# Rescheduling of the dense-phase coefficient products and their hi/lo splits on the Vector and Scalar engines

A Trainium2 kernel in raw Bass, reviewed for correctness before it was run.

## The reference

~~~python
import jax
import jax.numpy as jnp
from jax import lax
import numpy as np
D_MODEL = 1024
BATCH = 1
SEQ = 1024
DEPTH = 1
MIX_WIDTH = D_MODEL
GLA_WIDTH = MIX_WIDTH // 2
POOL_WIDTH = MIX_WIDTH - GLA_WIDTH
GLA_HEADS = 4
GLA_DV = GLA_WIDTH // GLA_HEADS
GLA_DK = GLA_DV // 2
GLA_KEY_WIDTH = GLA_HEADS * GLA_DK
GLA_GATE_RANK = 16
GLA_TAU = 16.0
GLA_CHUNK = 64
POOL_WINDOWS = (2, 4, 8, 16)
POOL_GROUPS = len(POOL_WINDOWS)
POOL_GROUP_WIDTH = POOL_WIDTH // POOL_GROUPS
PEER_HEADS = 8
PEER_NKEYS = 128
PEER_EXPERTS = PEER_NKEYS * PEER_NKEYS
PEER_QDIM = 256
PEER_HALF = PEER_QDIM // 2
PEER_TOPK = 16
PEER_TOKEN_BLOCK = 128
N_MOD = 6
EPS = 1e-6
IN_SIZES = (GLA_KEY_WIDTH, GLA_KEY_WIDTH, GLA_WIDTH, GLA_WIDTH, GLA_GATE_RANK, GLA_GATE_RANK, POOL_WIDTH)
IN_COLS = sum(IN_SIZES)
IN_SPLITS = tuple(int(s) for s in np.cumsum(IN_SIZES)[:-1])
kernel_name = "hybrid_gla_pool_peer_encoder_layer"
def rmsnorm(x, g):
    xf = x.astype(jnp.float32)
    y = xf * lax.rsqrt(jnp.mean(xf * xf, axis=-1, keepdims=True) + EPS)
    return (y * g.astype(jnp.float32)).astype(x.dtype)
def gla_chunked(q, k, v, log_a, strict):
    B, H, S, dk = q.shape
    dv = v.shape[-1]
    C = GLA_CHUNK
    n = S // C
    qc = q.reshape(B, H, n, C, dk).astype(jnp.float32)
    kc = k.reshape(B, H, n, C, dk).astype(jnp.float32)
    vc = v.reshape(B, H, n, C, dv).astype(jnp.float32)
    b = jnp.cumsum(log_a.reshape(B, H, n, C, dk), axis=3)
    b_last = b[:, :, :, -1:, :]
    q_dec = qc * jnp.exp(b)
    k_inv = kc * jnp.exp(-b)
    k_end = kc * jnp.exp(b_last - b)
    scores = jnp.einsum('bhnid,bhnjd->bhnij', q_dec, k_inv)
    mask = jnp.tril(jnp.ones((C, C), dtype=bool), k=-1 if strict else 0)
    scores = jnp.where(mask, scores, 0.0)
    o_intra = jnp.einsum('bhnij,bhnjv->bhniv', scores, vc)
    u = jnp.einsum('bhnjd,bhnjv->bhndv', k_end, vc)
    gamma = jnp.exp(b_last[:, :, :, 0, :])
    def step(state, inp):
        g_n, u_n = inp
        return g_n[..., None] * state + u_n, state
    init = jnp.zeros((B, H, dk, dv), jnp.float32)
    _, s_prev = lax.scan(step, init, (jnp.moveaxis(gamma, 2, 0), jnp.moveaxis(u, 2, 0)))
    s_prev = jnp.moveaxis(s_prev, 0, 2)
    o_inter = jnp.einsum('bhnid,bhndv->bhniv', q_dec, s_prev)
    return (o_intra + o_inter).reshape(B, H, S, dv)
def gla_group(q, k, v, r, af, ab, w_af, b_af, w_ab, b_ab, g_head):
    B, S, _ = q.shape
    def heads(t, d):
        return t.reshape(B, S, GLA_HEADS, d).transpose(0, 2, 1, 3)
    qh = heads(q, GLA_DK) * (GLA_DK ** -0.5)
    kh = heads(k, GLA_DK)
    vh = heads(v, GLA_DV)
    log_af = jax.nn.log_sigmoid((af @ w_af + b_af).astype(jnp.float32)) / GLA_TAU
    log_ab = jax.nn.log_sigmoid((ab @ w_ab + b_ab).astype(jnp.float32)) / GLA_TAU
    o_f = gla_chunked(qh, kh, vh, heads(log_af, GLA_DK), strict=False)
    o_b = jnp.flip(gla_chunked(jnp.flip(qh, 2), jnp.flip(kh, 2), jnp.flip(vh, 2),
                               jnp.flip(heads(log_ab, GLA_DK), 2), strict=True), 2)
    o = jnp.transpose(o_f + o_b, (0, 2, 1, 3)).astype(q.dtype)
    o = rmsnorm(o, g_head.reshape(GLA_HEADS, GLA_DV)).reshape(B, S, GLA_WIDTH)
    return o * jax.nn.silu(r)
def pool_group(p, w_pool, pool_scale):
    B, S, W = p.shape
    pf = p.astype(jnp.float32)
    cs = jnp.concatenate([jnp.zeros((B, 1, W), jnp.float32), jnp.cumsum(pf, axis=1)], axis=1)
    pos = jnp.arange(S)
    outs = []
    for gi, w in enumerate(POOL_WINDOWS):
        sl = slice(gi * POOL_GROUP_WIDTH, (gi + 1) * POOL_GROUP_WIDTH)
        lo = jnp.clip(pos - w // 2, 0, S)
        hi = jnp.clip(pos + w // 2, 0, S)
        seg = cs[:, :, sl]
        total = seg[:, hi] - seg[:, lo]
        count = (hi - lo).astype(jnp.float32)[None, :, None]
        outs.append(total / count - pf[:, :, sl])
    pooled = jnp.stack(outs, axis=2).astype(p.dtype)
    y = jnp.einsum('bsgc,gcd->bsgd', pooled, w_pool)
    return y.reshape(B, S, POOL_WIDTH) * pool_scale
def peer_ffn(h, w_q, sub_keys, u_tab, v_tab):
    B, S, D = h.shape
    T = B * S
    K = PEER_TOPK
    ht = h.reshape(T, D)
    q = (ht @ w_q).reshape(T, PEER_HEADS, 2, PEER_HALF)
    s = jnp.einsum('thpd,hpnd->thpn', q, sub_keys).astype(jnp.float32)
    vals, idx = lax.top_k(s, K)
    cand = vals[:, :, 0, :, None] + vals[:, :, 1, None, :]
    top_s, top_pos = lax.top_k(cand.reshape(T, PEER_HEADS, K * K), K)
    i1 = jnp.take_along_axis(idx[:, :, 0], top_pos // K, axis=-1)
    i2 = jnp.take_along_axis(idx[:, :, 1], top_pos % K, axis=-1)
    experts = (i1 * PEER_NKEYS + i2).reshape(T, PEER_HEADS * K)
    gates = jax.nn.softmax(top_s, axis=-1).reshape(T, PEER_HEADS * K)
    nb = T // PEER_TOKEN_BLOCK
    def block(args):
        xb, eb, gb = args
        a = jax.nn.gelu(jnp.einsum('td,ted->te', xb, u_tab[eb]), approximate=False)
        coeff = (gb * a.astype(jnp.float32)).astype(xb.dtype)
        return jnp.einsum('te,ted->td', coeff, v_tab[eb])
    y = lax.map(block, (ht.reshape(nb, PEER_TOKEN_BLOCK, D),
                        experts.reshape(nb, PEER_TOKEN_BLOCK, PEER_HEADS * K),
                        gates.reshape(nb, PEER_TOKEN_BLOCK, PEER_HEADS * K)))
    return y.reshape(B, S, D)
def setup_inputs(seed: int = 0) -> dict:
    key = jax.random.key(seed)
    ks = jax.random.split(key, 24)
    L, D = DEPTH, D_MODEL
    f32 = jnp.float32
    def nrm(k, shape, scale):
        return jax.random.normal(k, shape, f32) * scale
    def gain(k, shape):
        return 1.0 + 0.01 * jax.random.normal(k, shape, f32)
    return {
        "x": jax.random.normal(ks[0], (BATCH, SEQ, D), f32),
        "c": jax.random.normal(ks[1], (BATCH, D), f32),
        "w_mod": nrm(ks[2], (L, D, N_MOD * D), 0.5 * D ** -0.5),
        "b_mod": nrm(ks[3], (L, N_MOD * D), 0.01),
        "g_pre_mix": gain(ks[4], (L, D)),
        "g_post_mix": gain(ks[5], (L, D)),
        "w_in": nrm(ks[6], (L, D, IN_COLS), D ** -0.5),
        "w_alpha_f": nrm(ks[7], (L, GLA_GATE_RANK, GLA_KEY_WIDTH), GLA_GATE_RANK ** -0.5),
        "b_alpha_f": nrm(ks[8], (L, GLA_KEY_WIDTH), 0.01),
        "w_alpha_b": nrm(ks[9], (L, GLA_GATE_RANK, GLA_KEY_WIDTH), GLA_GATE_RANK ** -0.5),
        "b_alpha_b": nrm(ks[10], (L, GLA_KEY_WIDTH), 0.01),
        "g_gla_head": gain(ks[11], (L, GLA_WIDTH)),
        "w_pool": nrm(ks[12], (L, POOL_GROUPS, POOL_GROUP_WIDTH, POOL_GROUP_WIDTH), POOL_GROUP_WIDTH ** -0.5),
        "pool_scale": gain(ks[13], (L, POOL_WIDTH)),
        "w_out": nrm(ks[14], (L, MIX_WIDTH, D), MIX_WIDTH ** -0.5),
        "g_pre_ffn": gain(ks[15], (L, D)),
        "g_post_ffn": gain(ks[16], (L, D)),
        "w_peer_q": nrm(ks[17], (L, D, PEER_HEADS * PEER_QDIM), D ** -0.5),
        "peer_sub_keys": nrm(ks[18], (L, PEER_HEADS, 2, PEER_NKEYS, PEER_HALF), PEER_HALF ** -0.5),
        "peer_u": nrm(ks[19], (L, PEER_EXPERTS, D), D ** -0.5),
        "peer_v": nrm(ks[20], (L, PEER_EXPERTS, D), PEER_HEADS ** -0.5),
    }
def reference(x, c, w_mod, b_mod, g_pre_mix, g_post_mix, w_in, w_alpha_f, b_alpha_f, w_alpha_b, b_alpha_b,
              g_gla_head, w_pool, pool_scale, w_out, g_pre_ffn, g_post_ffn, w_peer_q, peer_sub_keys,
              peer_u, peer_v):
    cond = jax.nn.silu(c)
    for l in range(DEPTH):
        mod = cond @ w_mod[l] + b_mod[l]
        sh1, sc1, gt1, sh2, sc2, gt2 = [m[:, None, :] for m in jnp.split(mod, N_MOD, axis=-1)]
        h = rmsnorm(x, g_pre_mix[l]) * (1 + sc1) + sh1
        z = h @ w_in[l]
        q, k, v, r, af, ab, p = jnp.split(z, IN_SPLITS, axis=-1)
        o_gla = gla_group(q, k, v, r, af, ab, w_alpha_f[l], b_alpha_f[l], w_alpha_b[l], b_alpha_b[l],
                          g_gla_head[l])
        o_pool = pool_group(p, w_pool[l], pool_scale[l])
        mix = jnp.concatenate([o_gla.astype(x.dtype), o_pool.astype(x.dtype)], axis=-1) @ w_out[l]
        x = x + gt1 * rmsnorm(mix, g_post_mix[l])
        h2 = rmsnorm(x, g_pre_ffn[l]) * (1 + sc2) + sh2
        y = peer_ffn(h2, w_peer_q[l], peer_sub_keys[l], peer_u[l], peer_v[l])
        x = x + gt2 * rmsnorm(y, g_post_ffn[l])
    return x
_drawn_inputs = setup_inputs
def setup_inputs(seed=0):
    import zlib
    import numpy as np
    out = dict(_drawn_inputs(seed))
    spreads = {}
    factors = {'g_pre_mix': 2.835,
     'g_post_mix': 3.119,
     'b_alpha_f': 7.443,
     'b_alpha_b': 6.528,
     'g_gla_head': 4.303,
     'pool_scale': 3.539,
     'g_post_ffn': 8.0}
    for name, (base, spread) in spreads.items():
        noise = np.random.default_rng([zlib.crc32(name.encode()), seed]).standard_normal(out[name].shape)
        drawn = base * np.exp(spread * noise) if base else spread * noise
        out[name] = jnp.asarray(drawn.astype(out[name].dtype))
    for name, factor in factors.items():
        out[name] = (out[name] * factor).astype(out[name].dtype)
    return out
~~~

## The kernel before

This version passed the check below.

Parts that the change does not touch are left out, as marked.

~~~python
from contextlib import ExitStack
import numpy as np
import concourse.bass as bass
from concourse import mybir
F32 = mybir.dt.float32
F32R = mybir.dt.float32r
U32 = mybir.dt.uint32
ALU = mybir.AluOpType
ACT = mybir.ActivationFunctionType
AX = mybir.AxisListType.X
P = 128
D = 1024
S = 1024
KC = D // P
TT = S // P
HALF = 512
N_MOD = 6
EPS = 1e-6
GLA_HEADS, GLA_DK, GLA_DV = 4, 64, 128
PAIRS = GLA_HEADS // 2
CHUNK = 64
NCHUNK = S // CHUNK
TAU = 16.0
RANK = 16
WINDOWS = (2, 4, 8, 16)
PAD = WINDOWS[-1] // 2
HEADS, NKEYS, TOPK = 8, 128, 16
QTILES = 2 * HEADS
LOWEST = -3.0e38
N = NKEYS
CHOSEN = HEADS * TOPK
CAND = TOPK + (TOPK - 1) * TOPK // 2
EARLY = 3
GATHERED = 4
LATE = TT - EARLY
DENSE = TT - GATHERED
DTOK = DENSE * P
HEAD_TILES = EARLY
STAGES = 4
RAWS, SPLITS, GELUS, ACTS, ROWS = 4, 3, 3, 4, 7
TURN = 8
ROUND = 6
TOPK_STAGES = 13
PAIRS_OF_HEADS = HEADS // 2
TOPK_ORDER = (1, 2, 3, 4, 0)
TOPK_TILES = TT - HEAD_TILES
HEADS_STAGES = ((0, 1), (2, 3), (4, 5, 6), (7, 8, 9), (10, 11), (12,))
HEADS_LAST = len(HEADS_STAGES)
STEP_STAGES = ((0, 1), (2,), (3,), (4, 5), (6, 7), (8, 9), (10,), (11,), (12,))
PAIR_STEPS = len(STEP_STAGES)
SOFTMAX_AT = PAIRS_OF_HEADS * PAIR_STEPS
TOPK_FROM, TOPK_PERIOD = 7, 40
BATCH = 8
GTOK = 2 * BATCH
GROUP = 8
GATE_BATCHES = P // BATCH
GATE_STEPS = GATE_BATCHES + 1
GATES_FROM, GATES_EVERY = 46, 3
GATES_BEFORE = lambda m: len([s for s in range(DENSE * GATE_STEPS) if s % GATE_STEPS and GATES_FROM + GATES_EVERY * s < m])
EARLY_BATCHES, EARLY_BLOCKS = GATES_BEFORE(N + 2), (GATES_BEFORE(N) + 1) // 2
DENSE_FROM = GATES_FROM + GATES_EVERY * (DENSE * GATE_STEPS - 1) + 3
DENSE_ORDER = (2, 3, 0, 1)
GATE_PIECES = 2
POOL_ADDS = 2
ROWS_FROM, PICKS, BEATS = 133, 4, 4
ROW_EVERY = (5 / 12, 7 / 12)
PICKS_FROM, PICKS_AHEAD = N + 0.75, 12
LEAD = (1.5, 2.5)
VECS = [("b_mod", N_MOD * KC), ("g_pre_mix", KC), ("g_post_mix", KC), ("b_alpha_f", PAIRS),
        ("b_alpha_b", PAIRS), ("g_gla_head", GLA_HEADS), ("pool_scale", 4), ("g_pre_ffn", KC), ("g_post_ffn", KC)]
VCOL = {}
for _name, _n in VECS:
    VCOL[_name] = (sum(n for _, n in VCOL.values()), _n)
NVEC = sum(n for _, n in VECS)
MOD_TILES = N_MOD * KC
MOD_FIRST = 2 * KC
MOD_AT, MOD_GROUP = (3, 4, 5, 7, 8, 10, 11), 5
QKRP = 12
EXP_AT, SCAN_AT, SCANS_BY = (3, 6), (6, 9), 9
QUERY_TILES = (1, 2)
XN_GROUPS = ((0, 1, 2), (3, 4, 5), (6, 7))
# ... lines 82 to 85 left out
def tile_product(pe, acc, w_hi, w_lo, a_hi, a_lo, halves=(0, 1), chunks=range(KC)):
    for k in chunks:
        wh, wl = w_hi[:, k * P:(k + 1) * P], w_lo[:, k * P:(k + 1) * P]
        for w, a, first, last in ((wh, a_hi, k == 0, False), (wh, a_lo, False, False), (wl, a_hi, False, k == KC - 1)):
            for half in halves:
                cols = slice(half * HALF, (half + 1) * HALF)
                done = pe.matmul(acc[:, cols], w, a[:, k, cols], start=first, stop=last)
    return done
class Layer:
    def __init__(self, nc, t_in, out):
        self.nc, self.i, self.out = nc, t_in, out
def layer(nc, t_in, out):
    g = Layer(nc, t_in, out)
    with ExitStack() as ctx:
        def sem(name):
            return ctx.enter_context(nc.semaphore(name))
        def small(name, shape, dt=F32):
            return ctx.enter_context(nc.sbuf_tensor(name, shape, dt))
        g.sem = sem
        g.x1_d = nc.dram_tensor("x1_d", (TT, P, D), F32, kind="Internal").ap()
        g.s_d = nc.dram_tensor("s_d", (TOPK_TILES, HEADS // 2, P, 2, 2, NKEYS), F32, kind="Internal").ap()
        g.act_early = nc.dram_tensor("act_early", (NKEYS, P, EARLY * P), F32, kind="Internal").ap()
        g.act_late = nc.dram_tensor("act_late", (NKEYS, P, LATE * P), F32, kind="Internal").ap()
        g.gate_d = nc.dram_tensor("gate_d", (DTOK // GTOK, P, NKEYS, GTOK), F32, kind="Internal").ap()
        g.gate_rows_d = nc.dram_tensor("gate_rows_d", (1, 2 * D), F32, kind="Internal").ap()
# ... lines 111 to 133 left out
        with nc.psum_tensor("mix0", [P, D], F32) as mix0, nc.psum_tensor("mix1", [P, D], F32) as mix1:
# ... lines 135 to 139 left out
def modulation(g):
# ... lines 141 to 151 left out
    def sem(name):
        g.early_sems.append(g.early.enter_context(nc.semaphore(name)))
# ... lines 154 to 168 left out
    g.acc = [g.banks.enter_context(nc.psum_tensor(f"acc{n}", [P, S], F32)) for n in range(2)]
    tp = [g.banks.enter_context(nc.psum_tensor(f"turn{n}", [P, S], F32)) for n in range(2)]
# ... lines 171 to 191 left out
    def scalar(act):
        act.wait_ge(c_in, 16)
        act.activation(g.silu_row[:], g.silu_row[:], ACT.Silu).then_inc(silu_ready, 1)
        squares = 0
        for n, tiles in enumerate(XN_GROUPS):
            for t in tiles[1:]:
                act.wait_ge(x_in[t], 16)
                if squares:
# ... lines 200 to 204 left out
            act.wait_ge(eps_ready, 1)
            cols = slice(tiles[0], tiles[-1] + 1)
            act.activation(g.rstd[:, cols], g.ssq[:, cols], ACT.Sqrt, scale=1.0 / D, bias=g.eps[:]).then_inc(root_ready, 1)
        act.wait_ge(g.w_raw_in[0], 16)
# ... lines 209 to 220 left out
    def vector(dve):
# ... lines 222 to 242 left out
        def normalize(n):
            tiles = XN_GROUPS[n]
            cols = slice(tiles[0], tiles[-1] + 1)
            dve.wait_ge(root_ready, n + 1)
            dve.reciprocal(g.rstd[:, cols], g.rstd[:, cols]).then_inc(rstd_ready, 1)
            dve.wait_ge(rstd_ready, n + 1)
            for t in tiles:
                last = dve.tensor_scalar(x[:, t, :], x[:, t, :], g.rstd[:, t:t + 1], None, ALU.mult)
            last.then_inc(xn_ready, 1)
# ... lines 252 to 275 left out
    def tensor(pe):
        starts = {tiles[0]: n for n, tiles in enumerate(XN_GROUPS)}
        def turn(k):
            if k >= 2:
                pe.wait_ge(hf_ready, k - 1)
                pe.wait_ge(a_hi_ready, k - 1)
            for t in range(TT):
                if k == 0 and t in starts:
                    pe.wait_ge(xn_ready, starts[t] + 1)
                last = pe.transpose(tp[k % 2][:, t * P:(t + 1) * P], x[:, t, k * P:(k + 1) * P], g.ident)
# ... lines 286 to 301 left out
def projections(g):
# ... lines 303 to 328 left out
    POOL_AT = {1: 0, 3: 1, 4: 2, 6: 3}
# ... lines 330 to 333 left out
    VP = KC * HALF // D
# ... lines 335 to 337 left out
    with g.banks, nc.Block() as block:
# ... lines 339 to 343 left out
        def _(sp):
            modulate_sync(sp)
            late = i["w_mod"].rearrange("n p d -> p n d")
            def load_columns(r):
                first, count = mod_group(r)
                sp.dma_start(w_mod[:, 0:count, :], late[:, first:first + count, :]).then_inc(w_mod_in, 16)
            sp.dma_start(w_alpha[:], i["w_alpha"]).then_inc(w_alpha_in, 16)
            sp.wait_ge(g.a_lo_ready, KC)
            load_columns(0)
            sp.dma_start(reset, i["reset"]).then_inc(reset_in, 16)
            for n in range(2, QKRP + 1 + VP):
                if n + 2 < QKRP + 1 + VP:
                    sp.wait_ge(lo_ready, n + 1)
                    sp.dma_start(raw[n % 2][:], weight_tile(i, n + 2)).then_inc(raw_in[n % 2], 16)
                if n in MOD_AT and n != MOD_AT[-1]:
                    sp.wait_ge(mod_done, MOD_AT.index(n) + 1)
                    load_columns(MOD_AT.index(n) + 1)
# ... lines 361 to 422 left out
        def _(dve):
# ... lines 424 to 427 left out
            def mod_columns(r):
                dve.wait_ge(w_mod_in, (r + 1) * 16)
                first, count = mod_group(r)
                for s in range(count):
                    last = mod_column(g, dve, first + s, w_mod[:, s, :])
                last.then_inc(mod_done, 1)
            def logit(d, pair):
# ... lines 435 to 506 left out
        def _(pe):
# ... lines 508 to 518 left out
            def logit(d, pair):
                if d == 0 and pair == 0:
                    pe.wait_ge(w_alpha_in, 16)
                    pe.wait_ge(tile_out, 1)
# ... lines 523 to 550 left out
END_ORDER = (1, 0)
def attention(g):
# ... lines 553 to 581 left out
    with ExitStack() as banks:
        bank = lambda name: banks.enter_context(nc.psum_tensor(name, [P, 4, P], F32))
        sps = banks.enter_context(nc.psum_tensor("sps", [P, 2, 2, 4, P], F32))
# ... lines 585 to 599 left out
        def _(pe):
# ... lines 601 to 636 left out
            for m in range(TT * PAIRS):
# ... lines 638 to 640 left out
                pe.wait_ge(sc_out, m + 1)
                if pair == 0 and t >= 2:
                    pe.wait_ge(o_out, t - 1)
                if m == 0:
# ... lines 645 to 660 left out
        def _(dve):
# ... lines 662 to 698 left out
            for m in range(TT * PAIRS):
# ... lines 700 to 705 left out
                last.then_inc(sc_out, 1)
                if m > 2 and m % PAIRS == 1:
                    invert(m // PAIRS - 1)
            invert(TT - 1)
# ... lines 710 to 760 left out
MIX_ORDER = (4, 5, 6, 7, 0, 1, 2, 3)
WO_SLOTS, WO_AHEAD = 6, 4
def mix_out(g):
# ... lines 764 to 782 left out
    with ExitStack() as banks:
        otp = [banks.enter_context(nc.psum_tensor(f"otp{n}", [P, KC, P], F32)) for n in range(2)]
# ... lines 785 to 892 left out
        def _(pe):
            def turn_head(h):
# ... lines 895 to 898 left out
                last.then_inc(ot_ps, 1)
            def part(t, n, first, final):
                k = MIX_ORDER[n]
                cols = slice(t * P, (t + 1) * P)
                for m, w, start, stop in ((m_hi, wo_hi, first, False), (m_hi, wo_lo, False, False), (m_lo, wo_hi, False, final)):
                    for half in range(2):
                        out = slice(half * HALF, (half + 1) * HALF)
# ... lines 906 to 919 left out
            for n, t in order:
                k = MIX_ORDER[n]
                if t == 0 and n + 1 in (2, 3):
                    turn_head(n + 1)
                if t == 0:
# ... lines 925 to 927 left out
                    else:
                        pe.wait_ge(pooled_lo, n + 1)
                last = part(t, n, n == 0, n == KC - 1)
                if n == KC - 1:
                    last.then_inc(mixed, 1)
            for t in range(2, TT):
                pe.wait_ge(x1_ready, t - 1)
                for n in range(KC):
                    last = part(t, n, n == 0, n == KC - 1)
                last.then_inc(mixed, 1)
                transpose_xn(t - 2)
# ... lines 939 to 1046 left out
def chosen_rows(g, dve, s, chosen):
    dve.scalar_tensor_tensor(g.eidx[:, s, :].rearrange("p (h k) -> p h k", k=TOPK), chosen[:, :, :, 1], float(NKEYS),
                             chosen[:, :, :, 0], ALU.mult, ALU.add)
    dve.drain()
    return dve.tensor_scalar(g.aidx[:, s, :], g.eidx[:, s, :], float((EARLY if s < EARLY else LATE) * P),
                             g.token_col[:, s:s + 1], ALU.mult, ALU.add)
def token_numbers(g, dve):
    dve.scalar_tensor_tensor(g.match[:].rearrange("p a b -> p (a b)")[:, 0:P], g.ident, 1.0, g.iota, ALU.mult, ALU.mult,
                             accum_out=g.token_col[:, 0:1])
    dve.drain()
    for s in range(1, GATHERED):
        dve.tensor_scalar(g.token_col[:, s:s + 1], g.token_col[:, 0:1], float(s % EARLY * P), None, ALU.add)
def topk_turn(m):
    x, at = divmod(m - TOPK_FROM, TOPK_PERIOD)
    return (x, at) if m >= TOPK_FROM and x < TOPK_TILES else (None, None)
def gate_turn(m):
    step, odd = divmod(m - GATES_FROM, GATES_EVERY)
    if m < GATES_FROM or odd or step >= DENSE * GATE_STEPS:
        return None, None
    x, at = divmod(step, GATE_STEPS)
    return x, at - 1
def gate_batch(m):
    x, batch = gate_turn(m)
    return None if x is None or batch < 0 else x * GATE_BATCHES + batch
def onehot_buffer(b):
    return 0 if b < EARLY_BATCHES else 1
def gate_buffer(b):
    block = b // 2
    return block % 2 if block < EARLY_BLOCKS else 2
def gate_stores(s, block):
    return len([n for n in range(block) if gate_buffer(2 * n) == s])
def key_step(m):
    x, batch = gate_turn(m)
    if m < 2 or (x is not None and (batch < 0 or gate_batch(m) == 0)):
        return None
    return m < N, None if x is None else onehot_buffer(gate_batch(m))
def key_rounds(first):
    whole = lambda m: [key_step(n) for n in range(m, m + ROUND)]
    if first + ROUND > 2 * N or None in whole(first):
        return 0
    return next(n for n in range(1, 2 * N) if first + (n + 1) * ROUND > 2 * N or whole(first + n * ROUND) != whole(first))
def rows_by(m):
    if m < ROWS_FROM:
        return 0
    late = 2 * N - 1
    rows = 12 * (min(m, late) - ROWS_FROM + 1) // 5
    return min(GATHERED * CHOSEN, rows + max(0, m - late) * 12 // 7)
def row_issue(e):
    key_rows = rows_by(2 * N - 1)
    if e < key_rows:
        return ROWS_FROM + e * ROW_EVERY[0] - LEAD[0]
    return max(row_issue(key_rows - 1), 2 * N + (e - key_rows) * ROW_EVERY[1] - LEAD[1])
def picks_by(e):
    return min(GATHERED * CHOSEN, PICKS_AHEAD + e + 1) if e >= 0 else 0
def last_row_at(s):
    return next(m for m in range(3 * N) if rows_by(m) >= (s + 1) * CHOSEN)
def expert_buffers(g):
    nc, sem = g.nc, g.sem
    g.q = [g.at(f"q{s}", 4 * s, [P, S]) for s in range(2)]
    g.keys = g.at("keys", 8, [P, QTILES, NKEYS])
    g.stage = [g.at(f"stage{s}", 16 + 4 * s, [P, TT, NKEYS]) for s in range(STAGES)]
    g.tops_r = g.at("tops_r", 48, [P, HEAD_TILES, HEADS, TOPK])
    g.chosen_r = g.at("chosen_r", 49.5, [P, HEADS, HEAD_TILES, TOPK, 2])
    topk_buffers(g)
    free_hi, free_lo = g.at("free_hi", 128, [P, KC, S]), g.at("free_lo", 160, [P, KC, S])
    free_hi_r = g.at("free_hi_r", 128, [P, KC, S], F32R)
    g.onehot_1 = [g.at("onehot_1", 0, [P, BATCH, NKEYS], F32R)[:], free_hi_r[:, :, 0:NKEYS]]
    g.onehot_2 = [g.at("onehot_2", 4, [P, BATCH, 2 * NKEYS], F32R)[:], free_hi_r[:, :, NKEYS:3 * NKEYS]]
    blocks = [g.at(f"gate_block{s}", 12 + 8 * s, [P, KC, NKEYS // KC * GTOK])[:] for s in range(2)]
    g.gate_block = [*blocks, free_lo[:, :, 0:NKEYS // KC * GTOK]]
    g.ys = [g.at(f"ys{n}", 28 + 4 * n, [P, D]) for n in range(2)]
    g.x1_row = free_lo[:, :, NKEYS // KC * GTOK:EARLY * P]
    g.rows = [g.at(f"rows{s}", (0, 4, 8, 12, 16, 20, 24)[s], [P, D]) for s in range(ROWS)]
    g.total = g.at("total", 40, [P, D])
    g.picked_gates = g.at("picked_gates", 44, [P, GATHERED, CHOSEN])
    g.picked_act = g.at("picked_act", 46, [P, GATHERED * CHOSEN])
    g.raw = [g.at(f"raw{s}", 54 + 4 * s, [P, D]) for s in range(RAWS)]
    g.hi = [g.at(f"hi{s}", 70 + 4 * s, [P, D], F32R) for s in range(SPLITS)]
    g.lo = [g.at(f"lo{s}", 82 + 4 * s, [P, D], F32R) for s in range(SPLITS)]
    g.gelu = [g.at(f"gelu{s}", 94 + 2.5 * s, [P, LATE * P]) for s in range(GELUS)]
    g.slots = g.at("slots", 116, [P, 3, P])
    g.gate_hi = g.at("gate_hi", 117.5, [P, P], F32R)
    g.norm = g.at("norm", 194, [P, HEAD_TILES * HEADS])
    g.coef = g.at("coef", 194.25, [P, 2, TURN])
    g.gates_a = g.at("gates_a", 194.5, [P, 2, HEADS, TOPK])
    g.chosen_a = g.at("chosen_a", 120, [P, 2, HEADS, TOPK, 2])
    g.tops_a = g.at("tops_a", 122, [P, 2, HEADS, TOPK])
    g.s_work = [g.at(f"s_work{s}", 124 + 2 * s, [P, 2, 2, NKEYS]) for s in range(2)]
    g.eidx = g.at("eidx", 192, [P, GATHERED, CHOSEN], U32)
    g.aidx = g.at("aidx", 118, [P, GATHERED, CHOSEN], U32)
    g.act_in = [g.at(f"act_in{s}", 120 + 2 * s, [P, DTOK]) for s in range(ACTS)]
    g.cf = [g.at(f"cf{s}", (52, 48)[s], [P, DTOK]) for s in range(2)]
    g.c_hi = [g.at("c_hi0", 50, [P, DTOK], F32R)[:], *(free_hi_r[:, k, HALF:] for k in (0, 1))]
    g.c_lo = [g.at("c_lo0", 36, [P, DTOK], F32R)[:], *(free_hi_r[:, k, HALF:] for k in (2, 3))]
    g.junk = g.at("junk_y", 94, [P, D])
    g.gt = [g.at("gt0", 102, [P, KC, HALF])[:], free_lo[:, :, HALF:]]
    g.x1_dense = [g.at(f"x1_dense{t}", 102 + 4 * t, [P, D]) for t in range(DENSE)]
    g.y = g.rows[0:DENSE]
    g.keys_in = sem("keys_in")
    g.s_stored = [sem(f"s_stored{s}") for s in range(STAGES)]
    g.q_done, g.q_out, g.s_done, g.s_out = (sem(n) for n in ("q_done", "q_out", "s_done", "s_out"))
    g.heads_read, g.heads_done, g.pairs_read, g.pairs_done = (sem(n) for n in (
        "heads_read", "heads_done", "pairs_read", "pairs_done"))
    g.raw_in = [sem(f"raw_in{s}") for s in range(RAWS)]
    g.hi_ready, g.lo_ready, g.tile_done, g.gelu_done = (sem(n) for n in ("hi_ready", "lo_ready", "tile_done", "gelu_done"))
    g.act_stored = [sem(f"act_stored{s}") for s in range(GELUS)]
    g.s_in = [sem(f"s_in{s}") for s in range(2)]
    g.shifted, g.exps, g.slots_ready, g.slots_ps = (sem(n) for n in ("shifted", "exps", "slots_ready", "slots_ps"))
    g.compared, g.beats = sem("compared"), sem("beats")
# ... lines 1156 to 1187 left out
def expert_product(g, pe, m, later=0):
# ... lines 1189 to 1200 left out
    for k in range(KC):
        wh, wl = w_hi[:, k * P:(k + 1) * P], w_lo[:, k * P:(k + 1) * P]
        for w, a, first, last in ((wh, g.a_hi, k == 0, False), (wh, g.a_lo, False, False), (wl, g.a_hi, False, k == KC - 1)):
            for dst, cols in parts:
                done = pe.matmul(dst, w, a[:, k, cols], start=first, stop=last)
        if m >= N and k % 2 and k < KC - 1:
            done.then_inc(g.beats, 1)
    done.then_inc(g.tile_done, 1)
# ... lines 1209 to 1284 left out
def sweeps_sync(g, sp):
# ... lines 1286 to 1304 left out
    for m in range(2 * N):
        sp.wait_ge(g.lo_ready, m + 1)
        load_raw(g, sp, m + RAWS)
        x, at = topk_turn(m)
        if x is not None and at % PAIR_STEPS == 1 and at // PAIR_STEPS < PAIRS_OF_HEADS:
            k = x * PAIRS_OF_HEADS + at // PAIR_STEPS + 1
            if k < TOPK_TILES * PAIRS_OF_HEADS:
                load_pair(k)
        x, batch = gate_turn(m - 1)
        if x is not None and batch > 0 and batch % 2 == 1:
            b = x * GATE_BATCHES + batch
            sp.wait_ge(g.gate_out, b + 1)
# ... lines 1317 to 1332 left out
    for n in range(N):
# ... lines 1334 to 1337 left out
        if n + ACTS < N:
# ... lines 1339 to 1342 left out
            load_dense_act(g, sp, n + ACTS)
        group, part = n // GROUP + 1, n % GROUP
        if group < N // GROUP and part < KC // GATE_PIECES:
            if n == 0:
                sp.wait_ge(g.tile_done, 2 * N)
            elif part == 0:
                sp.wait_ge(g.cf_ready, n)
            load_gates(g, sp, group, range(part * GATE_PIECES, (part + 1) * GATE_PIECES))
        if n == N - GROUP + 1:
            sp.wait_ge(g.cf_ready, N - GROUP)
# ... lines 1353 to 1359 left out
            sp.wait_ge(g.y_added, q + 1)
        else:
            sp.wait_ge(g.y_out, q + 1 - POOL_ADDS)
        n = GATHERED + t
        sp.dma_start(g.out[n * P:(n + 1) * P, :], g.y[t][:]).then_inc(g.y_stored, 16)
    sp.wait_ge(g.total_stored, 16 * GATHERED)
    sp.wait_ge(g.y_stored, 16 * DENSE)
def sweeps_scalar(g, act):
    def exponents(gates, turn):
        act.wait_ge(g.shifted, turn + 1)
        act.activation(gates, gates, ACT.Exp).then_inc(g.exps, 1)
    def gate_evacuation(b):
        act.wait_ge(g.gate_ps, b + 1)
        s = gate_buffer(b)
        if b % 2 == 0:
            act.wait_ge(g.gate_stored[s], 16 * gate_stores(s, b // 2))
        act.activation(g.gate_columns(b), g.gate_psum(0), ACT.Copy).then_inc(g.gate_high, 1)
    def weigh(b, part):
        act.wait_ge(g.compared, b + 1)
        onehot, first = g.onehot_2[onehot_buffer(b)], b % GATE_BATCHES * BATCH
        gate = (g.gate_hi[:].bitcast(F32), g.slots[:, 2, :])[part]
        for t in range(BATCH):
            last = act.activation(onehot[:, t, part * NKEYS:(part + 1) * NKEYS], onehot[:, t, NKEYS:].bitcast(F32), ACT.Copy,
                                  scale=gate[:, first + t:first + t + 1])
        last.then_inc(g.onehot_ready, 1)
    def activate(m):
        act.wait_ge(g.tile_done, m + 1)
        if m >= GELUS:
            act.wait_ge(g.act_stored[m % GELUS], 16 * (m // GELUS))
        if m < N:
            act.activation(g.gelu[m % GELUS][:, 0:EARLY * P], g.mps[m % 2][:, 0:EARLY * P], ACT.Gelu).then_inc(g.gelu_done, 1)
        else:
            wide = LATE * P // 2
            act.activation(g.gelu[m % GELUS][:].rearrange("p (a b) -> p a b", b=wide),
                           g.mps[m % 2][:].rearrange("p (a b) -> p a b", b=HALF)[:, :, 0:wide], ACT.Gelu).then_inc(g.gelu_done, 1)
    def split_coefficients(n):
        act.wait_ge(g.cf_ready, n + 1)
        if n == 0:
            act.wait_ge(g.heads_done, HEADS)
        if n >= SPLITS:
            act.wait_ge(g.tile_done, 2 * N + n - SPLITS + 1)
        split_hi(act, g.c_hi[n % SPLITS], g.cf[n % 2][:]).then_inc(g.chi_ready, 1)
    def gathered_root(s):
        act.wait_ge(g.total_ready, s + 1)
        if s:
            act.wait_ge(g.total_out, s)
        if s < GATHERED - 1:
            act.activation(g.x1_row, g.total[:].rearrange("p (k c) -> p k c", k=KC), ACT.Square, accum_out=g.ssq[:, s:s + 1])\
               .then_inc(g.total_ssq, 1)
        else:
            act.activation(g.junk[:], g.total[:], ACT.Square, accum_out=g.ssq[:, s:s + 1]).then_inc(g.total_ssq, 1)
        act.wait_ge(g.total_ssq, s + 1)
        act.activation(g.rstd[:, s:s + 1], g.ssq[:, s:s + 1], ACT.Sqrt, scale=1.0 / D, bias=g.eps[:]).then_inc(g.total_root, 1)
    for m in range(3 * N):
        if m >= 2 * N - 1 and m + 1 < 3 * N:
            split_coefficients(m + 1 - 2 * N)
        if m + 2 < 3 * N:
            split_expert_hi(g, act, m + 2)
        if gate_batch(m - 1) is not None:
            gate_evacuation(gate_batch(m - 1))
        if gate_batch(m + 1) is not None:
            weigh(gate_batch(m + 1), 0)
        if m == HEADS_LAST + 1:
            exponents(g.gates_r, 0)
        x, at = topk_turn(m)
        if x is not None and at == SOFTMAX_AT + 1:
            exponents(g.gates_a[:, x % 2], x + 1)
        for s in range(GATHERED):
            if m == last_row_at(s) + 1:
                gathered_root(s)
        if m < 2 * N:
            activate(m)
        if gate_batch(m + 1) is not None:
            weigh(gate_batch(m + 1), 1)
    for q, t in enumerate(DENSE_ORDER):
        n = GATHERED + t
        act.wait_ge(g.y_summed, q + 1)
        act.activation(g.junk[:], g.yps[t], ACT.Square, accum_out=g.ssq[:, n:n + 1]).then_inc(g.y_ssq, 1)
        act.wait_ge(g.y_ssq, q + 1)
        act.activation(g.rstd[:, n:n + 1], g.ssq[:, n:n + 1], ACT.Sqrt, scale=1.0 / D, bias=g.eps[:]).then_inc(g.y_root, 1)
def sweeps_vector(g, dve):
    def take_slots(x):
        dve.wait_ge(g.slots_ps, x + 1)
        dve.tensor_copy(g.slots[:], g.sps_all[:, 0, 0:3, :])
        dve.drain()
        dve.tensor_copy(g.gate_hi[:], g.slots[:, 2, :])
        dve.drain()
        dve.tensor_tensor(g.slots[:, 2, :], g.slots[:, 2, :], g.gate_hi[:].bitcast(F32), ALU.subtract)
        dve.drain()
    def compare(b):
        first = b % GATE_BATCHES * BATCH
        if b:
            dve.wait_ge(g.gate_ps, b)
        full = [P, BATCH, NKEYS]
        u = onehot_buffer(b)
        for n, rows in enumerate((g.onehot_1[u], g.onehot_2[u][:, :, NKEYS:])):
            last = dve.tensor_tensor(rows, g.iota.unsqueeze(1).to_broadcast(full),
                                     g.slots[:, n, first:first + BATCH].unsqueeze(2).to_broadcast(full), ALU.is_equal)
        last.then_inc(g.compared, 1)
    def add_gate_low(b):
        dve.wait_ge(g.gate_high, b + 1)
        dst = g.gate_columns(b)
        dve.tensor_tensor(dst, dst, g.gate_psum(1), ALU.add).then_inc(g.gate_out, 1)
    def topk_steps(m):
        x, at = topk_turn(m)
        if x is None:
            return
        pair, step = divmod(at, PAIR_STEPS)
        gates = g.gates_a[:, x % 2]
        if pair < PAIRS_OF_HEADS:
# ... lines 1470 to 1486 left out
            for stage in HEADS_STAGES[m]:
                head_stage(g, dve, HEADS - 1, stage)
        if m == HEADS_LAST:
            shift_topk(g, dve, g.gates_r, g.tops_r[:].rearrange("p c h k -> p (c h) k"), HEAD_TILES * HEADS)
        if m == HEADS_LAST + 2:
            norm_topk(g, dve, g.gates_r, HEAD_TILES * HEADS, 0)
            for c in range(HEAD_TILES):
                last = chosen_rows(g, dve, c, g.chosen_r[:, :, c])
            last.then_inc(g.chosen_ready, 1)
    def add_row(e):
        turn, col = divmod(e, TURN)
        cols = slice(turn * TURN, (turn + 1) * TURN)
        if col == 0:
            dve.wait_ge(g.picked_in[turn % PICKS], 16 * TURN * (turn // PICKS + 1))
            gates = g.picked_gates[:].rearrange("p a b -> p (a b)")
            dve.tensor_tensor(g.coef[:, turn % 2, :], g.picked_act[:, cols], gates[:, cols], ALU.mult).then_inc(g.coef_ready, 1)
            dve.wait_ge(g.coef_ready, turn + 1)
        row, coef = g.rows[e % ROWS], g.coef[:, turn % 2, col:col + 1]
        sums, row = g.ys[e % 2][:], row[:]
        dve.wait_ge(g.rows_in[e % ROWS], 16 * (e // ROWS + 1))
        if e % CHOSEN < 2:
            dve.tensor_scalar(sums, row, coef, None, ALU.mult).then_inc(g.rows_done, 1)
        else:
            dve.wait_ge(g.rows_done, e - 1)
            dve.scalar_tensor_tensor(sums, row, coef, sums, ALU.mult, ALU.add).then_inc(g.rows_done, 1)
    def sum_gathered(s):
        dve.wait_ge(g.rows_done, (s + 1) * CHOSEN)
        if s:
            dve.wait_ge(g.total_stored, 16 * s)
        dve.tensor_tensor(g.total[:], g.ys[0][:], g.ys[1][:], ALU.add).then_inc(g.total_ready, 1)
    def finish_gathered(s):
        dve.wait_ge(g.total_root, s + 1)
        dve.reciprocal(g.rstd[:, s:s + 1], g.rstd[:, s:s + 1])
        dve.drain()
        dve.scalar_tensor_tensor(g.total[:], g.total[:], g.rstd[:, s:s + 1], g.gate_rows[:, 1, :], ALU.mult, ALU.mult)\
           .then_inc(g.total_scaled, 1)
        dve.wait_ge(g.total_scaled, s + 1)
        dve.wait_ge(g.x1_row_in, 16 * (s + 1))
        total = g.total[:].rearrange("p (k c) -> p k c", k=KC)
        dve.tensor_tensor(total, total, g.x1_row, ALU.add).then_inc(g.total_out, 1)
    def coefficients(n):
        if n >= 2:
            dve.wait_ge(g.clo_ready, n - 1)
        dve.wait_ge(g.act_in_sem[n % ACTS], 16 * (n // ACTS + 1))
        if n % GROUP == 0:
            dve.wait_ge(g.gt_in[n // GROUP % 2], 16 * KC * (n // GROUP // 2 + 1))
        pieces = lambda a: a[:].rearrange("p (k j t) -> p k j t", k=KC, t=GTOK)
        gates = g.gt[n // GROUP % 2].rearrange("p k (j n t) -> p k j n t", n=GROUP, t=GTOK)[:, :, :, n % GROUP, :]
        dve.tensor_tensor(pieces(g.cf[n % 2]), gates, pieces(g.act_in[n % ACTS]), ALU.mult)\
           .then_inc(g.cf_ready, 1)
    def coefficients_lo(n):
        dve.wait_ge(g.chi_ready, n + 1)
        split_lo(dve, g.c_lo[n % SPLITS], g.cf[n % 2][:], g.c_hi[n % SPLITS]).then_inc(g.clo_ready, 1)
    for m in range(3 * N):
        if 2 * N - 2 <= m < 3 * N - 2:
            coefficients(m + 2 - 2 * N)
        if m + 2 < 3 * N:
            split_expert_lo(g, dve, m + 2)
        if 2 * N - 1 <= m < 3 * N - 1:
            coefficients_lo(m + 1 - 2 * N)
        first_tiles(m)
        x, batch = gate_turn(m - 1)
        if x is not None and batch < 0:
            take_slots(x)
        elif x is not None:
            add_gate_low(x * GATE_BATCHES + batch)
        if gate_batch(m + 2) is not None:
            compare(gate_batch(m + 2))
        topk_steps(m)
        for s in range(GATHERED):
            if m == last_row_at(s) + 3:
                finish_gathered(s)
        for e in range(rows_by(m - 1), rows_by(m)):
            add_row(e)
            if e % CHOSEN == CHOSEN - 1:
                sum_gathered(e // CHOSEN)
    if last_row_at(GATHERED - 1) + 3 >= 3 * N:
        finish_gathered(GATHERED - 1)
    for q, t in enumerate(DENSE_ORDER):
        n = GATHERED + t
        dve.wait_ge(g.y_root, q + 1)
        dve.reciprocal(g.rstd[:, n:n + 1], g.rstd[:, n:n + 1])
        dve.drain()
        dve.scalar_tensor_tensor(g.y[t][:], g.yps[t], g.rstd[:, n:n + 1], g.gate_rows[:, 1, :], ALU.mult, ALU.mult)\
           .then_inc(g.y_scaled, 1)
        if q < POOL_ADDS:
            continue
        dve.wait_ge(g.y_scaled, q + 1)
        dve.wait_ge(g.x1_dense_in, 16 * DENSE)
        dve.tensor_tensor(g.y[t][:], g.y[t][:], g.x1_dense[t][:], ALU.add).then_inc(g.y_out, 1)
def sweeps_gpsimd(g, pool):
    v_table = g.i["v"].rearrange("n p d -> (n p) d")
    act_tables = [a.rearrange("n p s -> (n p s)").unsqueeze(1) for a in (g.act_early, g.act_late)]
    index = lambda a, e: a[:, e // CHOSEN, e % CHOSEN:e % CHOSEN + 1]
    def act_complete(last):
        for s in range(GELUS):
            pool.wait_ge(g.act_stored[s], 16 * ((last - s) // GELUS + 1))
    def pick_act(e):
        turn = e // TURN
        if e == EARLY * CHOSEN:
            act_complete(2 * N - 1)
            pool.wait_ge(g.chosen_ready, 2)
        if turn >= PICKS and e % TURN == 0:
            pool.wait_ge(g.picked_in[turn % PICKS], 16 * TURN * (turn // PICKS))
        pool.indirect_dma_start(out=g.picked_act[:, e:e + 1], out_offset=None, in_=act_tables[e // (EARLY * CHOSEN)],
                                in_offset=bass.IndirectOffsetOnAxis(ap=index(g.aidx, e), axis=0))\
            .then_inc(g.picked_in[turn % PICKS], 16)
    def fetch_row(e):
        if e >= ROWS:
            pool.wait_ge(g.rows_done, e - ROWS + 1)
        pool.indirect_dma_start(out=g.rows[e % ROWS][:], out_offset=None, in_=v_table,
                                in_offset=bass.IndirectOffsetOnAxis(ap=index(g.eidx, e), axis=0))\
            .then_inc(g.rows_in[e % ROWS], 16)
    def pace(position):
# ... lines 1601 to 1623 left out
def sweeps_tensor(g, pe):
# ... lines 1625 to 1642 left out
    def dense_product(n, later=0):
# ... lines 1644 to 1648 left out
        for q, t in enumerate(DENSE_ORDER):
            if n == 0 and q == 0:
                pe.wait_ge(g.gate_out, DENSE * GATE_BATCHES)
            if n == 0 and q >= 2:
                pe.wait_ge(g.gelu_done, 2 * N + q - 3)
            ch, cl = g.c_hi[s][:, t * P:(t + 1) * P], g.c_lo[s][:, t * P:(t + 1) * P]
            for k, (c, v) in enumerate(((ch, v_hi), (ch, v_lo), (cl, v_hi))):
                for half in range(2):
                    cols = slice(half * HALF, (half + 1) * HALF)
                    done = pe.matmul(g.yps[t][:, cols], c, v[:, cols], start=n == 0 and k == 0, stop=n == N - 1 and k == 2)
            if n == N - 1:
                done.then_inc(g.y_summed, 1)
# ... lines 1661 to 1664 left out
    def key_steps(m):
        expert_product(g, pe, m)
        x, batch = gate_turn(m)
        if x is not None and batch < 0:
            transpose_slots(x)
        elif x is not None:
# ... lines 1671 to 1689 left out
def experts(g):
    nc = g.nc
    expert_buffers(g)
    with nc.psum_tensor("sps_all", [P, 2, TT, NKEYS], F32) as sps_all, nc.Block() as block:
        g.sps_all = sps_all
        g.sps = [sps_all[:, n] for n in range(2)]
        g.gps = sps_all[:].rearrange("p a (t l) n -> p (a t) (l n)", l=2)
        g.gate_psum = lambda part: g.gps[:, :, part * NKEYS:(part + 1) * NKEYS].rearrange("p t (k n) -> p k n t", k=KC)
        g.gate_columns = lambda b: g.gate_block[gate_buffer(b)].rearrange("p k (n t) -> p k n t", t=GTOK)[
            :, :, :, BATCH * (b % 2):BATCH * (b % 2 + 1)]
# ... lines 1700 to 1720 left out
def lay_out(a):
    f = np.ascontiguousarray
    one = {k: np.asarray(v)[0] for k, v in a.items() if k not in ("x", "c")}
    cols = lambda v: np.asarray(v).reshape(-1, P).T
    tiles = lambda w, n: f(w.reshape(KC, P, n, P).transpose(2, 1, 0, 3).reshape(n, P, KC * P))
    rows = lambda w: f(w.reshape(-1, P, w.shape[1]).transpose(1, 0, 2))
    w_in = one["w_in"]
# ... lines 1728 to 1740 left out
    return {
# ... lines 1742 to 1747 left out
        "w_mod": f(one["w_mod"].T.reshape(MOD_TILES, P, D)),
        "w_qkrp": tiles(np.concatenate([q, k, r, p], 1), QKRP),
        "w_rank": tiles(rank, 1)[0],
        "w_v": f(v.reshape(4, 2, P, vw).transpose(0, 2, 1, 3).reshape(4, P, 2 * vw)),
        "w_alpha": w_alpha,
        "w_pool": f(one["w_pool"].transpose(1, 0, 2)),
        "w_out": rows(one["w_out"]),
        "w_q": tiles(one["w_peer_q"], QTILES),
        "keys": f(one["peer_sub_keys"].reshape(QTILES, NKEYS, P).transpose(2, 0, 1)),
        "u": f(one["peer_u"].reshape(NKEYS, NKEYS, KC, P).transpose(1, 3, 2, 0).reshape(NKEYS, P, KC * P)),
        "v": f(one["peer_v"].reshape(NKEYS, NKEYS, D).transpose(1, 0, 2)),
    }
def kernel(**inputs):
# ... lines 1761 to 1764 left out
    t_in = {n[3:]: nc.dram_tensor(n, a.shape, F32, kind="ExternalInput").ap() for n, a in arrays.items()}
    out = nc.dram_tensor("out", (S, D), F32, kind="ExternalOutput").ap()
# ... lines 1767 to 1770 left out
~~~

## The change

The last N steps multiply gates by stored activations, split each coefficient tile into hi and lo parts, and feed the dense value products on the Tensor engine. The change moves the products and splits one step further ahead, so the coefficients for tile n are ready two steps before use instead of one. `coefficients_at` and `splits_at` give the new order. A short transition at steps 2N and 2N+1 catches up by one tile, after which every step does `coefficients(n + 3)` and the split of n + 2.

~~~diff
--- before.py
+++ after.py
@@ -1097,8 +1097,16 @@
         return ROWS_FROM + e * ROW_EVERY[0] - LEAD[0]
     return max(row_issue(key_rows - 1), 2 * N + (e - key_rows) * ROW_EVERY[1] - LEAD[1])
 def picks_by(e):
     return min(GATHERED * CHOSEN, PICKS_AHEAD + e + 1) if e >= 0 else 0
+def coefficients_at(m):
+    n = m - 2 * N
+    first, last = ((n + 2,), ()) if n < 0 else ((2,), (3,)) if n == 0 else ((), (4,)) if n == 1 else ((n + 3,), ())
+    return [[q for q in part if 0 <= q < N] for part in (first, last)]
+def splits_at(m):
+    n = m - 2 * N
+    tiles = (n + 1,) if n < 1 else (2, 3) if n == 1 else (n + 2,)
+    return [q for q in tiles if 0 <= q < N]
 def last_row_at(s):
     return next(m for m in range(3 * N) if rows_by(m) >= (s + 1) * CHOSEN)
 def expert_buffers(g):
     nc, sem = g.nc, g.sem
@@ -1410,10 +1418,10 @@
             act.activation(g.junk[:], g.total[:], ACT.Square, accum_out=g.ssq[:, s:s + 1]).then_inc(g.total_ssq, 1)
         act.wait_ge(g.total_ssq, s + 1)
         act.activation(g.rstd[:, s:s + 1], g.ssq[:, s:s + 1], ACT.Sqrt, scale=1.0 / D, bias=g.eps[:]).then_inc(g.total_root, 1)
     for m in range(3 * N):
-        if m >= 2 * N - 1 and m + 1 < 3 * N:
-            split_coefficients(m + 1 - 2 * N)
+        for n in splits_at(m):
+            split_coefficients(n)
         if m + 2 < 3 * N:
             split_expert_hi(g, act, m + 2)
         if gate_batch(m - 1) is not None:
             gate_evacuation(gate_batch(m - 1))
@@ -1537,14 +1545,16 @@
     def coefficients_lo(n):
         dve.wait_ge(g.chi_ready, n + 1)
         split_lo(dve, g.c_lo[n % SPLITS], g.cf[n % 2][:], g.c_hi[n % SPLITS]).then_inc(g.clo_ready, 1)
     for m in range(3 * N):
-        if 2 * N - 2 <= m < 3 * N - 2:
-            coefficients(m + 2 - 2 * N)
+        for n in coefficients_at(m)[0]:
+            coefficients(n)
         if m + 2 < 3 * N:
             split_expert_lo(g, dve, m + 2)
-        if 2 * N - 1 <= m < 3 * N - 1:
-            coefficients_lo(m + 1 - 2 * N)
+        for n in splits_at(m):
+            coefficients_lo(n)
+        for n in coefficients_at(m)[1]:
+            coefficients(n)
         first_tiles(m)
         x, batch = gate_turn(m - 1)
         if x is not None and batch < 0:
             take_slots(x)
~~~

## The check

The check is the build for the chip, then a run in the instruction-level simulator with its race detector on. The run must end, and the outputs must be finite and agree with the reference within bounds. The ways it can end:

A. it passes
B. a data race: two accesses to the same memory (SBUF, PSUM or DRAM) that nothing orders, a PSUM bank conflict among them
C. a semaphore race: a wait that different increments can meet, or an increment or clear that is not ordered with a wait and can change what the wait sees
D. deadlock or hang: instructions wait on each other for ever, whether the build finds the cycle, the simulator stops, or the run times out
E. NaN or inf turns up in an output or on the way
F. wrong values: finite, but they differ from the reference by more than the check allows
G. a read of memory that was never written or still holds another tile's data, or an access out of bounds
H. the build refuses the kernel: no space, an operand or instruction that the hardware rules do not allow, or a check of the builder such as low-precision accumulation
I. the chip stops the program with an error

## The review, before the run

Write j = m − 2N.

**Coverage.**
- `coefficients_at` yields 0 (j=−2), 1 (j=−1), 2 then 3 (j=0), 4 (j=1), 5 (j=2), and so on to 127 (j=124).
- `splits_at` yields 0 (j=−1), 1 (j=0), 2 and 3 (j=1), 4 (j=2), and so on to 127 (j=125).
- Each tile appears once and in order on both engines, so the counts of `cf_ready`, `chi_ready` and `clo_ready` still mean "tile n done". The filter `0 <= q < N` removes both tails.

**Deadlock at the transition (main risk).** `split_expert_lo(m + 2)` on Vector needs `split_expert_hi(m + 2)` on Scalar, which now follows that step's coefficient splits.
- j=0: Scalar needs `cf_ready` 2, given at j=−1. Vector then runs `coefficients(2)`, the expert split, `coefficients_lo(1)` and `coefficients(3)`. That last one needs `clo_ready` 2, which was just issued.
- j=1: Scalar runs splits 2 and 3 before `split_expert_hi(2N+3)`. They need `cf_ready` 3 and 4, both from Vector j=0. Split 3 also needs `tile_done` 2N+1. Dense product 0 depends only on the c and v splits of tile 0, the gates and the GELUs up to 2N−1, all earlier.
- j=1 on Vector: `coefficients_lo(2)`, `coefficients_lo(3)`, then `coefficients(4)`, which needs `clo_ready` 3.
- j≥2: split j+2 needs `cf_ready` j+3, given in Vector step j−1. It also needs `tile_done` 2N+j, the threshold the expert split of tile 2N+j+2 would need for its three slots. Product j−1 uses c and v tiles split by step j−2. No cycle.

**`cf` (two slots).** `coefficients(n)` waits for `clo_ready` n−1, so both readers of tile n−2 have finished. For example, `coefficients(5)` waits for 4, and `coefficients_lo(3)` ran at j=1.

**`c_hi`/`c_lo` (three slots).** `act.wait_ge(g.tile_done, 2 * N + n - SPLITS + 1)` is unchanged, and `c_lo` is covered through `chi_ready`. Slots 1 and 2 lie in `free_hi_r[:, k, HALF:]`, which looks like the activation operand read by late key products. Split 1 still follows `activate(2N-1)`, which waits for `tile_done` 2N. The onehot buffers use columns 0..383 only.

**`act_in` (four slots).** Tile j+3 is read at step j, and sync loads it in its iteration j−1. If that iteration waits for `lo_ready` 2N+j, as the first loop's pattern suggests, Vector gave it at step j−3. Even if sync infers a free slot from `lo_ready` alone, `coefficients(n)` still precedes `split_expert_lo(2N+n)` for every n.

**`gt`.** Group 1 is loaded in sync iterations 0–3 and first read at j=5. Later groups wait for `cf_ready` n with n a multiple of 8, and are read 13 steps into the window or later. The `x1_dense` reuse of `gt0` waits for `cf_ready` 120.

**Gathered rows.** `last_row_at` is 186, 239, 307 and 382, clear of the transition. At step j the rows needed are issued no later than about position 2N+j−2, and Vector has already waited for product j−1 (j≥1).

**Least trusted place.** The sync code for the gathered totals is not shown. Tile n+4 is now needed at step n+1 instead of n+2. If sync waited for the third `total_out` (Vector step 310) in its iteration 309, ahead of `load_dense_act`, Vector would wait at step 310 for that load and both would stop. A wait in iteration 310 or later is safe, and that is the natural place because `finish_gathered` runs at `last_row_at + 3`.

**Also safe.** Arithmetic, dtypes, shapes and operands are unchanged, so numerics and build legality carry over. Each of `cf_ready`, `chi_ready` and `clo_ready` keeps its single incrementing engine. The conditional tuple expressions parse as intended, and the loop variable `n` clashes with nothing.

Chances: A 88%, B 3%, C 1%, D 5%, E 0.5%, F 1%, G 1%, H 0.4%, I 0.1%.

Forecast: A

## The result

The version passed the check. It also gave the right result on a Trainium2 chip.

## An earlier try

An earlier version of this change deadlocked:

~~~text
DeadlockException: Deadlock detected!
simulate(): machine quiescent with 40 timeline(s) still parked — deadlock:
  core 0 I-12877: parked on SemWait { wait: SyncWait { sync_type: semaphore, id: 109, ant_name: Some("clo_r"), wait_mode: sem_ge_imm, wait_value: Some(3), wait_reg: None }, receive_overhead_ns: 11 }
  core 0 I-17333: parked on SemWait { wait: SyncWait { sync_type: semaphore, id: 250, ant_name: Some("rows_done"), wait_mode: sem_ge_imm, wait_value: Some(297), wait_reg: None }, receive_overhead_ns: 8 }
  core 0 I-22539: parked on DeviceAcquire { device: Engine { engine: PE, component: WAIT_STAGE }, role: OTHER, parts: DeviceParts { mask: 65535, mode: 0 } }
  core 0 I-22539: parked on SemWait { wait: SyncWait { sync_type: semaphore, id: 109, ant_name: Some("clo_r"), wait_mode: sem_ge_reg, wait_value: None, wait_reg: Some("PE_tmp_22536") }, receive_overhead_ns: 29 }
  core 0 I-22540: parked on DeviceAcquire { device: Engine { engine: PE, component: WAIT_STAGE }, role: OTHER, parts: DeviceParts { mask: 65535, mode: 0 } }
  core 0 I-22541: parked on DeviceAcquire { device: Engine { engine: PE, component: WAIT_STAGE }, role: OTHER, parts: DeviceParts { mask: 65535, mode: 0 } }
[cut]
~~~

From that version to this one:

~~~diff
--- before.py
+++ after.py
@@ -1094,24 +1094,24 @@
 def row_issue(e):
     key_rows = rows_by(2 * N - 1)
     if e < key_rows:
         return ROWS_FROM + e * ROW_EVERY[0] - LEAD[0]
     return max(row_issue(key_rows - 1), 2 * N + (e - key_rows) * ROW_EVERY[1] - LEAD[1])
 def picks_by(e):
     return min(GATHERED * CHOSEN, PICKS_AHEAD + e + 1) if e >= 0 else 0
 def coefficients_at(m):
     n = m - 2 * N
-    return [n + 2] if n < 0 else [2, 3] if n == 0 else [n + 3]
+    first, last = ((n + 2,), ()) if n < 0 else ((2,), (3,)) if n == 0 else ((), (4,)) if n == 1 else ((n + 3,), ())
+    return [[q for q in part if 0 <= q < N] for part in (first, last)]
 def splits_at(m):
     n = m - 2 * N
-    return [n + 1] if n < 1 else [2, 3] if n == 1 else [n + 2]
-def in_pass(tiles):
-    return [n for n in tiles if 0 <= n < N]
+    tiles = (n + 1,) if n < 1 else (2, 3) if n == 1 else (n + 2,)
+    return [q for q in tiles if 0 <= q < N]
 def last_row_at(s):
     return next(m for m in range(3 * N) if rows_by(m) >= (s + 1) * CHOSEN)
 def expert_buffers(g):
     nc, sem = g.nc, g.sem
     g.q = [g.at(f"q{s}", 4 * s, [P, S]) for s in range(2)]
     g.keys = g.at("keys", 8, [P, QTILES, NKEYS])
     g.stage = [g.at(f"stage{s}", 16 + 4 * s, [P, TT, NKEYS]) for s in range(STAGES)]
     g.tops_r = g.at("tops_r", 48, [P, HEAD_TILES, HEADS, TOPK])
     g.chosen_r = g.at("chosen_r", 49.5, [P, HEADS, HEAD_TILES, TOPK, 2])
@@ -1413,19 +1413,19 @@
             act.wait_ge(g.total_out, s)
         if s < GATHERED - 1:
             act.activation(g.x1_row, g.total[:].rearrange("p (k c) -> p k c", k=KC), ACT.Square, accum_out=g.ssq[:, s:s + 1])\
                .then_inc(g.total_ssq, 1)
         else:
             act.activation(g.junk[:], g.total[:], ACT.Square, accum_out=g.ssq[:, s:s + 1]).then_inc(g.total_ssq, 1)
         act.wait_ge(g.total_ssq, s + 1)
         act.activation(g.rstd[:, s:s + 1], g.ssq[:, s:s + 1], ACT.Sqrt, scale=1.0 / D, bias=g.eps[:]).then_inc(g.total_root, 1)
     for m in range(3 * N):
-        for n in in_pass(splits_at(m)):
+        for n in splits_at(m):
             split_coefficients(n)
         if m + 2 < 3 * N:
             split_expert_hi(g, act, m + 2)
         if gate_batch(m - 1) is not None:
             gate_evacuation(gate_batch(m - 1))
         if gate_batch(m + 1) is not None:
             weigh(gate_batch(m + 1), 0)
         if m == HEADS_LAST + 1:
             exponents(g.gates_r, 0)
@@ -1540,25 +1540,25 @@
             dve.wait_ge(g.gt_in[n // GROUP % 2], 16 * KC * (n // GROUP // 2 + 1))
         pieces = lambda a: a[:].rearrange("p (k j t) -> p k j t", k=KC, t=GTOK)
         gates = g.gt[n // GROUP % 2].rearrange("p k (j n t) -> p k j n t", n=GROUP, t=GTOK)[:, :, :, n % GROUP, :]
         dve.tensor_tensor(pieces(g.cf[n % 2]), gates, pieces(g.act_in[n % ACTS]), ALU.mult)\
            .then_inc(g.cf_ready, 1)
     def coefficients_lo(n):
         dve.wait_ge(g.chi_ready, n + 1)
         split_lo(dve, g.c_lo[n % SPLITS], g.cf[n % 2][:], g.c_hi[n % SPLITS]).then_inc(g.clo_ready, 1)
     for m in range(3 * N):
-        for n in in_pass(coefficients_at(m))[0:1]:
+        for n in coefficients_at(m)[0]:
             coefficients(n)
         if m + 2 < 3 * N:
             split_expert_lo(g, dve, m + 2)
-        for n in in_pass(splits_at(m)):
+        for n in splits_at(m):
             coefficients_lo(n)
-        for n in in_pass(coefficients_at(m))[1:]:
+        for n in coefficients_at(m)[1]:
             coefficients(n)
         first_tiles(m)
         x, batch = gate_turn(m - 1)
         if x is not None and batch < 0:
             take_slots(x)
         elif x is not None:
             add_gate_low(x * GATE_BATCHES + batch)
         if gate_batch(m + 2) is not None:
             compare(gate_batch(m + 2))
~~~

## Which parts matter

Each of these was run through the same check:

- the change without its part at lines 1414 to 1415 (from `if m >= 2 * N - 1 and m + 1 < 3 * N:`) of the kernel before: passed the check
- the change without its part at lines 1541 to 1546 (from `if 2 * N - 2 <= m < 3 * N - 2:`) of the kernel before: passed the check

## Why

Write j = m − 2N, with N = 128.

**The transition at j = 1.** `coefficients(n)` opens with `dve.wait_ge(g.clo_ready, n - 1)`, and in the printed code only `coefficients_lo` on the same engine raises `clo_ready`. Vector runs `coefficients_lo(0)` at j = −1 and `coefficients_lo(1)` at j = 0, so the count is 2 when j = 1 begins. `coefficients(4)` needs 3. In the passing version `coefficients_at` gives `((), (4,))` there, so Vector runs `coefficients_lo(2)` and `coefficients_lo(3)` first, and the count is 4 when the wait is reached.

The earlier try returned the same tile as the first entry of a list, and `[0:1]` put it at the head of the step. In code order the waiter is `coefficients(4)` and the holder is `coefficients_lo(2)`, later in the same Vector step, so the engine waited on its own later instruction. Expanding both versions shows no other difference in order; `in_pass` became a filter inside the helpers.

The log fits. It shows `clo_r` with `wait_value: Some(3)`. It also shows `rows_done` at `Some(297)`. `rows_by(256)` is 12·123//5 + 12//7 = 295 + 1 = 296, so Vector had finished its rows through m = 256. `add_row(296)` in step 257 had not run. `fetch_row(303)` waits for 303 − 7 + 1 = 297, after `fetch_row(302)` has passed its wait for 296. The printed lines do not name the engine of the `clo_r` wait for 3 or of the `rows_done` wait, and the log is cut.

**The other transition steps.** At j = 0, `coefficients(3)` needs 2 and follows `coefficients_lo(1)`. At j = 2, `coefficients(5)` needs 4, reached at j = 1. From then on the wait is met by the step before.

**`cf`, two slots.** The same wait protects the slot. `coefficients_lo(n - 2)` reads the old tile, and it waits for `chi_ready`, so Scalar has read that tile too. Lowering the wait to pass the earlier try would have let `coefficients(4)` overwrite `cf[0]` while tile 2 was still to be split (not run).

**`c_hi` and `c_lo`, three slots.** `act.wait_ge(g.tile_done, 2 * N + n - SPLITS + 1)` holds split 3 until tile 0's product is done. `coefficients_lo` follows through `chi_ready`. Tiles 0 to 2 split in the same steps as before; only tile 3 onward moves one step earlier.

**`gt`.** Refills from the third group on and the `x1_dense` load wait on `cf_ready` counts, so earlier products cannot misalign them. At n = 8 the refill waits for 8 products, all of group 0.

**The runs with one part left out.** With the old Scalar order, `coefficients_lo(j + 2)` waits for Scalar's step j + 1, where the split comes first. It needs `cf_ready` j + 3, given by Vector in an earlier step. With the old Vector order, Scalar's split of j + 2 waits for `coefficients(j + 2)`, which opens Vector's step j. Both passed. The two engines therefore need not move together; the semaphores carry the order.

**Not settled.** The runs show no timing, so any gain is unknown. The Sync engine's place for the gathered totals is in lines left out; the passing run shows only that it did not block.

## On a chip

The version gave the right result on a Trainium2 chip, but one correct run does not cover every relative timing of the engines. The VectorE page says consecutive Vector instructions do not make a read of the first one's output safe; here `cf_ready` and `chi_ready` stand between `coefficients(n)` and `coefficients_lo(n)`, which rests on the code.

## The review in hindsight

The forecast was right. The deciding step was the trace of Vector at j = 1: "`coefficients_lo(2)`, `coefficients_lo(3)`, then `coefficients(4)`, which needs `clo_ready` 3." That is the order in which the earlier try differed, and the review compared it with a count instead of assuming the step was uniform. Its check of `coefficients(3)` after `coefficients_lo(1)` at j = 0 closed the matching place one step earlier.

The review gave its least trust to the Sync engine's wait on the gathered totals. That was fair, since those lines are left out, and the pass shows that the place did not block. It did not say that the empty first tuple at j = 1 is what keeps the schedule alive, although its own numbers imply it.

## What to carry to other kernels

When work is moved ahead on an engine, expand the transition steps by hand and write the semaphore count before every wait, because the steady state can be sound while one catch-up step is not. Look first for waits that the same engine must satisfy: the increment has to stand earlier in that engine's program. After a deadlock, use the other parked waits to date the stop; here the `rows_done` value fixed the Vector step.
